# A change to a kernel

A Trainium2 kernel in raw Bass. Each change is traced through the code before it is run; then its result is given, and at the end why.

## The inputs

From the reference program:

~~~python
D_MODEL = 1024
BATCH = 1
SEQ = 512
DEPTH = 2
GRID_W = 64
CTX_LEN = 256
HEAD_DIM = 64
ATTN_DIM = D_MODEL // 2
N_Q_HEADS = ATTN_DIM // HEAD_DIM
N_KV_HEADS = N_Q_HEADS // 4
Q_PER_KV = N_Q_HEADS // N_KV_HEADS
KV_DIM = N_KV_HEADS * HEAD_DIM
GMLP_DIM = D_MODEL - ATTN_DIM
GMLP_GROUP_DIM = 128
N_GMLP_GROUPS = GMLP_DIM // GMLP_GROUP_DIM
CHUNK = 128
MIX_DIM = ATTN_DIM + GMLP_DIM
IN_DIM = ATTN_DIM + 2 * KV_DIM + 2 * GMLP_DIM
FF_DIM = 4 * D_MODEL
Q_BLOCK = 128
ROPE_THETA = 10000.0
EPS = 1e-6
N_MOD = 6
D_MIX = 1024
MLA_HEADS = 6
MLA_Q_RANK = 256
MLA_KV_RANK = 128
MLA_NOPE = 64
MLA_ROPE = 32
MLA_V = 64
POOL_WINDOWS = (2, 4, 8, 16)
POOL_GROUP = 64
POOL_WIDTH = POOL_GROUP * len(POOL_WINDOWS)
FOX_HEADS = 6
FOX_HEAD_DIM = 64
FOX_GATE_BIAS_INIT = 2.0
BLOCK_Q = 128
D_FF = 2816
IN_Q_A = MLA_Q_RANK
IN_KV_A = MLA_KV_RANK
IN_K_ROPE = MLA_ROPE
IN_POOL = POOL_WIDTH
IN_FOX_QKV = 3 * FOX_HEADS * FOX_HEAD_DIM
IN_FOX_F = FOX_HEADS
_drawn_inputs = setup_inputs
def setup_inputs(seed=0):
    out = dict(first_inputs(seed))
    for name, value in second_inputs(seed + 1).items():
        if name != "x":
            out[name + "_2"] = value
    return out
def setup_inputs(seed=0):
    import zlib
    import numpy as np
    out = dict(_drawn_inputs(seed))
    spreads = {}
    factors = {'ctx': 3.222,
     'norm1_g': 4.04,
     'q_norm_g': 8.0,
     'k_norm_g': 8.0,
     'gmlp_norm_g': 6.942,
     'b_spatial': 7.113,
     'norm2_g': 2.79,
     'ffn1_norm_2': 8.0,
     'mix_norm_2': 7.382,
     'q_a_norm_2': 8.0,
     'kv_a_norm_2': 21.626,
     'pool_scale_2': 8.0,
     'ffn2_norm_2': 8.0,
     'final_norm_2': 7.877}
    for name, (base, spread) in spreads.items():
        noise = np.random.default_rng([zlib.crc32(name.encode()), seed]).standard_normal(out[name].shape)
        drawn = base * np.exp(spread * noise) if base else spread * noise
        out[name] = __import__('jax').numpy.asarray(drawn.astype(out[name].dtype))
    for name, factor in factors.items():
        out[name] = (out[name] * factor).astype(out[name].dtype)
    return out
~~~

## The kernel

This version passes the check below. Parts that the changes do not touch are left out, as marked.

~~~python
import math
import numpy as np
import concourse.bass as bass
from concourse import mybir
F32 = mybir.dt.float32
F32R = mybir.dt.float32r
ALU = mybir.AluOpType
ACT = mybir.ActivationFunctionType
AX = mybir.AxisListType
P = 128
D = 1024
KD = D // P
T = 512
C = 256
TT = T // P
# ... lines 16 to 79 left out
def build_program(nc, a, out):
    from contextlib import ExitStack
    ctx = ExitStack()
    with ctx:
# ... lines 84 to 149 left out
        def zt(i, s="lat"):
            if s == "lat":
                return z[:, i * T:(i + 1) * T]
            return z[:, 14 * T + i * C:14 * T + (i + 1) * C]
# ... lines 154 to 178 left out
        class Stage:
            def __init__(self, kind, counts, chunks=0, **spec):
                self.kind, self.spec = kind, spec
# ... lines 182 to 187 left out
            def __getattr__(self, n):
                return self.spec[n]
# ... lines 190 to 200 left out
        for l in range(L):
# ... lines 202 to 214 left out
            for s in more[::-1]:
# ... lines 216 to 220 left out
                Stage("attention", dict(s_ready=U, s_max=U, p_exp=U, p_inv=U, p_norm=U, p_turned=groups, q_his=n_prep, q_los=n_prep,
                                        pt_act=groups // 2, pt_dve=groups // 2, pv_done=U, ao_copied=8,
                                        ao_hi=4, ao_lo=4, gm_hi=4 * len(more) * (s == "lat"), gm_lo=4 * len(more) * (s == "lat")),
                      first=True, s=s, l=l, nq=nq, heads=8, qk=heads_qk, last_keys=s == more[-1],
# ... lines 225 to 236 left out
        for l in range(L):
# ... lines 238 to 241 left out
            for part in ("ffn1", "mix", "ffn2"):
                if part == "mix":
# ... lines 244 to 249 left out
                    mixer = z2.spec["mixer"] = stages[-1]
                    U = 12 * TT
                    Stage("attention", dict(s_ready=U, s_max=U, p_exp=U, p_inv=U, p_norm=U, p_turned=U, q_his=22, q_los=22, sel_done=6, o_zero=2, c_rows=2, c_lo=2, pt_act=U,
                                            pv_done=U, ao_copied=12, ao_hi=6, ao_lo=6),
                          first=False, s="lat", l=l, nq=TT, heads=12, mixer=mixer)
# ... lines 255 to 275 left out
        def kt_of(st):
            return st.spec.get("kt", KD)
# ... lines 278 to 288 left out
        def feed(st, blocks, per_chunk):
            first = len(feed_pieces)
# ... lines 291 to 295 left out
            for c, n in enumerate(per_chunk):
                feed_of[id(st), c] = range(first, first + n)
                first += n
            assert first == len(feed_pieces)
        later = [(1, b) for b in range(12)]
        for st in stages:
# ... lines 302 to 307 left out
            elif st.kind in ("linear_sqrelu", "linear_r") and st.l == 0 and later and st.spec.get("src", "w_ff2") == "w_ff2":
# ... lines 309 to 350 left out
        def q_sums(b, sets, i0, i1):
            nt = TT + CT * ("ctx" in sets)
            return bank(b)[:, 0:8 * nt].rearrange("p (t h) -> p t h", h=8)[:, :, 2 * i0:2 * i1]
        def q_scales(sets, i0, i1):
            nt = TT + CT * ("ctx" in sets)
            return rq[:, 0:nt, 2 * i0:2 * i1]
# ... lines 357 to 375 left out
        def att_p(st, u, n):
            if st.first:
                return scr[:, (7424, 8192, 3584)[u % 3]:(7424, 8192, 3584)[u % 3] + n]
            return (scr[:, 8064:8576], scr[:, 8576:9088], zt(0), zt(1))[u % 4][:, 0:n]
        def att_pt(st, u, c0, c1):
            p0 = (8960 + 768 * (u % 3)) if st.first else 9088 + 512 * (u % 3)
            return scr[:, p0 + c0:p0 + c1]
        def att_out(st, n):
            p0 = 0 if st.first else 11136
# ... lines 385 to 395 left out
        def n_keys(st, qt):
            if st.first:
# ... lines 398 to 410 left out
        def on_act(st, i):
            return i % 2 == 0 if st.first else True
        def copies(st, i, act):
            return sum(on_act(st, j) == act for j in range(i))
        def lag(st):
            return 2 if st.first else 3
        def s_slot(st, u, n):
            b = 2 * (u % 2) if st.first else u % 4
            return ps[:, b * BANK:b * BANK + n]
        def s_depth(st):
            return 2 if st.first else 4
        def prepares(st, u):
            hd, qt = unit(st, u)
            if st.first:
# ... lines 425 to 458 left out
        def out_tile(st, hd):
            if st.first:
                return hd // 2
            return hd // 2 if hd < MLA_H else 5 + (hd - MLA_H) // 2
        with nc.Block() as block:
            @block.sync
            def _(sp):
                def load_chunk(st, c, slot, kt, src):
# ... lines 467 to 470 left out
                    dst = w_raw[:, slot, 0:kt * P].rearrange("p (k m) -> p k m", m=P)[:, :, off:off + width]
                    sp.dma_start(dst, src).then_inc(w_loaded[slot], 16)
# ... lines 473 to 620 left out
            def _(pe):
                def products(dst, wslot, kt, hi, lo, n, before=None):
                    for k in range(kt):
# ... lines 624 to 627 left out
                        nc.tensor.matmul(dst, wl, hi[:, k, 0:n], start=(k == 0), stop=False)
                        nc.tensor.matmul(dst, wh, lo[:, k, 0:n], start=False, stop=False)
                        mm = nc.tensor.matmul(dst, wh, hi[:, k, 0:n], start=False, stop=(k == kt - 1))
                    return mm
                def norm_sum(st, banks):
                    pe.wait_ge(S["sumsq"], st.at("sumsq", 0))
                    for s in st.sets:
                        mm = nc.tensor.matmul(bank(banks[s], W[s]), konst[:, K_AVG_D:K_AVG_D + P],
                                              sq_sum2 if st.spec.get("block2", True) else sq_sum[s], start=True, stop=True)
# ... lines 637 to 689 left out
                for st in stages:
# ... lines 691 to 699 left out
                    elif st.kind == "mod":
                        def turn_x(i0, i1):
                            for i in range(i0, i1):
# ... lines 703 to 742 left out
                    elif st.kind == "linear_z":
# ... lines 744 to 765 left out
                        def q_squares(b, i0, i1):
                            for s in st.more:
                                for t in range(W[s] // P):
                                    for i in range(i0, i1):
# ... lines 770 to 921 left out
                    elif st.kind == "linear_glu":
# ... lines 923 to 925 left out
                        first = st.group == 0
                        run_linear(st, free, up_banks, {"lat": st.x}, inputs="h_lo" if first else None, sums=first)
# ... lines 928 to 940 left out
                    elif st.kind == "attention":
                        if st.first:
# ... lines 943 to 958 left out
                        def scores(u):
# ... lines 960 to 963 left out
                            dst = s_slot(st, u, n)
                            if st.first and u == 1:
# ... lines 966 to 968 left out
                            if st.first:
                                if qt == 0:
                                    pe.wait_ge(S["q_los"], st.at("q_los", hd))
                                    pe.wait_ge(S["k_los"], st.qk.at("k_los", 2 + 2 * (hd // 4)))
                                q = q_hl[:, hd % 2, qt * P:(qt + 1) * P]
                                for c0 in range(0, n, BANK):
                                    c1 = min(n, c0 + BANK)
                                    nc.tensor.matmul(dst[:, c0:c1], q, k_hi[:, hd // 4, c0:c1], start=True, stop=False)
                                    mm = nc.tensor.matmul(dst[:, c0:c1], q, k_lo[hd // 4][:, c0:c1], start=False, stop=True)
                            else:
# ... lines 979 to 989 left out
                                nc.tensor.matmul(dst, ql[0:r1, t0:t1], kh[0:r1, 0:n], start=True, stop=False)
                                nc.tensor.matmul(dst, qh[0:r1, t0:t1], kl[0:r1, 0:n], start=False, stop=False)
                                nc.tensor.matmul(dst, qh[0:r1, t0:t1], kh[0:r1, 0:n], start=False, stop=False)
                                mm = nc.tensor.matmul(dst[:, n - P:n], ident_r[:], mask_r[:], start=False, stop=True)
# ... lines 994 to 1008 left out
                        def values(v):
# ... lines 1010 to 1015 left out
                            if st.first and v == 0:
# ... lines 1017 to 1021 left out
                            for kt in range(nk):
                                if st.first:
# ... lines 1024 to 1051 left out
            def _(act):
                def split(g, slot, kt, width=None):
# ... lines 1054 to 1058 left out
                    turn = turns(g, slot)
                    act.wait_ge(w_loaded[slot], turn)
# ... lines 1061 to 1064 left out
                def root(dst, src):
                    return nc.scalar.activation(dst, src, ACT.Sqrt, bias=eps_col[:, 0:1])
# ... lines 1067 to 1074 left out
                def hi_copy(dst, src, bias=None):
                    if bias is None:
                        return nc.scalar.activation(dst, src, ACT.Copy)
                    return nc.scalar.activation(dst, src, ACT.Identity, bias=bias)
                def prepare(qk, s, hd):
                    if s == "lat":
                        act.wait_ge(S["q_fin"], qk.at("q_fin", 2 + hd // 2))
                    else:
                        act.wait_ge(S["z_taken"], qk.at("z_taken", 11 + hd // 2))
# ... lines 1084 to 1092 left out
                def take_out(st, hd):
# ... lines 1094 to 1098 left out
                    v = 64 * (hd // 4) if st.first else r
# ... lines 1100 to 1104 left out
                for st in stages:
                    if st.kind == "setup":
# ... lines 1107 to 1115 left out
                        for i in range(2 * (TT + CT)):
                            act.wait_ge(S["x_turned"], i + 1)
                            t, k0 = i // 2, 4 * (i % 2)
                            dst = x_lat[:, k0:k0 + 4, t * P:(t + 1) * P] if t < TT else \
                                x_ctx[:, k0:k0 + 4, (t - TT) * P:(t - TT + 1) * P]
                            nc.scalar.activation(dst, bank(i % 4).rearrange("p (j t) -> p j t", j=4), ACT.Copy
# ... lines 1122 to 1186 left out
                    elif st.kind == "linear_z":
# ... lines 1188 to 1243 left out
                        for i0, i1, b in ((0, 3, 2), (3, 4, 6)):
                            act.wait_ge(S["q_ms"], st.at("q_ms", 1 + i0 // 3))
                            root(q_scales(st.more, i0, i1), q_sums(b, st.more, i0, i1)).then_inc(S["q_root"], 1)
# ... lines 1247 to 1254 left out
                    elif st.kind == "linear_sqrelu":
                        def pair(c, nkt):
                            for s in range(2):
# ... lines 1258 to 1265 left out
                                for name in st.sets:
                                    dst = m1h_lat if name == "lat" else m1h_ctx
                                    o = hi_copy(dst[:, tile_ds(c + s), :].rearrange("p a t -> p (a t)"), ff_t[name][s])
# ... lines 1269 to 1286 left out
                    elif st.kind == "attention":
# ... lines 1288 to 1290 left out
                        for u in range(U + lag(st) + 3):
# ... lines 1292 to 1298 left out
                            if u < U:
# ... lines 1300 to 1305 left out
                                nc.scalar.activation(att_p(st, u, n), s_slot(st, u, n), ACT.Exp, bias=nmax[:, i:i + 1],
                                                     scale=q_scale(st, u) if st.first else 1.0,
# ... lines 1308 to 1311 left out
                            if st.first and u >= 3 and u % 2 and u // 2 <= len(st.gm):
                                s2, g = st.gm[u // 2 - 1]
                                hi_copy(HH[s2][:, 4 + g, :], zt(6 + g, s2)).then_inc(S["gm_hi"], 1)
                            if not st.first and u == 6:
# ... lines 1316 to 1318 left out
                            if u < U and prepares(st, u):
                                if st.first:
                                    prepare(st.qk, *prepares(st, u))
# ... lines 1322 to 1330 left out
            def _(dve):
# ... lines 1332 to 1389 left out
                def low(dst, src, hi):
                    return nc.vector.tensor_tensor(dst, src, hi.bitcast(F32), ALU.subtract)
# ... lines 1392 to 1404 left out
                def lower_k(qk, kv):
                    own = slice(64 * kv, 64 * kv + 64)
                    dve.wait_ge(S["k_his"], qk.at("k_his", 2 * kv + 2))
# ... lines 1408 to 1410 left out
                for st in stages:
# ... lines 1412 to 1433 left out
                            if m:
                                link(nc.vector.tensor_tensor(sq_tmp["ctx"], x_ctx[:, m, :], x_ctx[:, m, :], ALU.mult))
                                o = nc.vector.tensor_tensor(sq_sum["ctx"], sq_sum["ctx"], sq_tmp["ctx"], ALU.add)
                            else:
                                o = nc.vector.tensor_tensor(sq_sum["ctx"], x_ctx[:, 0, :], x_ctx[:, 0, :], ALU.mult)
                            if m < KD - 1:
                                link(o)
                        o.then_inc(S["sumsq"], 1)
                        for n in range(1, 4):
                            take_rows(n)
                    elif st.kind == "mod":
                        pass
                    elif st.kind == "norm":
                        add_biases()
                        dve.wait_ge(S["root_ready"], st.at("root_ready", 1))
                        for s in st.sets:
                            rs = rstd2 if st.block2 else norm_rs[s]
                            o = nc.vector.reciprocal(rs, rs)
                        o.then_inc(S["rstd_ready"], 1)
                        dve.wait_ge(S["rstd_ready"], st.at("rstd_ready", 1))
                        if st.chunk0 == 0:
                            for g in range(2):
                                split(g, g, KD)
                            dve.wait_ge(S["mod_turned"], 1)
                            link(nc.vector.tensor_tensor(modv[:, 0, 0:16, :], bank(2, 32).rearrange("p (m c) -> p m c", c=2),
                                                         bmod[:, 0:16].unsqueeze(2).to_broadcast([P, 16, 2]), ALU.add))
                            gain(0, 0, 2).then_inc(S["madd"], 1)
                            dve.wait_ge(S["madd"], 1)
                        items = [(m, s) for s in st.sets for m in range(KD)]
                        def lower(i):
                            m, s = items[i]
                            dve.wait_ge(S["h_hi"], st.at("h_hi", i + 1))
                            nc.vector.scalar_tensor_tensor(HL[s][:, m, :], norm_tmp[i % 2][:, 0:W[s]], st.b_col(s, m),
                                                           HH[s][:, m, :].bitcast(F32), ALU.add, ALU.subtract
                                                           ).then_inc(S["h_lo"], 1)
                        for i, (m, s) in enumerate(items):
                            if st.to_h:
                                if i >= 2:
                                    dve.wait_ge(S["h_lo"], st.at("h_lo", i - 1))
                                nc.vector.scalar_tensor_tensor(norm_tmp[i % 2][:, 0:W[s]], X[s][:, m, :], st.a_col(s, m),
                                                               norm_rs[s], ALU.mult, ALU.mult).then_inc(S["norm_t"], 1)
                                if i >= 1:
                                    lower(i - 1)
                            else:
                                nc.vector.scalar_tensor_tensor(X[s][:, m, :], X[s][:, m, :], st.a_col(s, m),
                                                               rstd2, ALU.mult, ALU.mult).then_inc(S["y_ready"], 1)
                        if st.to_h:
                            lower(len(items) - 1)
                    elif st.kind == "linear_z":
                        add_biases()
                        def g_stats(j, first, last):
                            tiles = g_tiles(j, st.more)
                            for n in range(first, last):
                                g, s, t = tiles[n]
                                o = nc.vector.bn_stats(stats[:, n, :], g_bank(g, s)[:, t * P:(t + 1) * P])
                            link(o)
                            for n in range(first, last):
                                o = nc.vector.bn_aggr(mv[:, n, :], stats[:, n, :])
                            link(o)
                            if last == len(tiles):
                                nc.vector.tensor_scalar(grs[:, 0:last, :], mv[:, 0:last, 1:2], EPS, None, ALU.add
                                                        ).then_inc(S["g_var"], 1)
                        def g_rstd(j):
                            n = len(g_tiles(j, st.more))
                            dve.wait_ge(S["g_root"], st.at("g_root", j + 1))
                            link(nc.vector.reciprocal(grs[:, 0:n, :], grs[:, 0:n, :]))
                            nc.vector.scalar_tensor_tensor(gmu[:, 0:n, :], mv[:, 0:n, 0:1], -1.0, grs[:, 0:n, :], ALU.mult, ALU.mult
                                                           ).then_inc(S["g_rs"], 1)
                        def gated(j):
                            dve.wait_ge(S["g_mixed"], st.at("g_mixed", j + 1))
                            dve.wait_ge(S["z_taken"], st.at("z_taken", 8 + 2 * j))
                            for g in (2 * j, 2 * j + 1):
                                for s in st.more:
                                    nt = W[s] // P
                                    o = nc.vector.scalar_tensor_tensor(
                                        zt(10 + g, s).rearrange("p (t c) -> p t c", t=nt),
                                        g_bank(g, s).rearrange("p (t c) -> p t c", t=nt),
                                        pc[:, R_GM + 4 * st.l + g:R_GM + 4 * st.l + g + 1],
                                        ws_bias[:, g:g + 1, :].to_broadcast([P, nt, P]), ALU.mult, ALU.add)
                                link(o)
                                for s in st.more:
                                    o = nc.vector.tensor_tensor(zt(6 + g, s), zt(10 + g, s), zt(6 + g, s), ALU.mult)
                                o.then_inc(S["gm_t"], 1)
                        def turn(i, n, dst):
                            dve.wait_ge(S["q_rot"], st.at("q_rot", n + 1))
                            if n:
                                dve.wait_ge(S["q_fin"], st.at("q_fin", n))
                            link(nc.vector.tensor_tensor(rope_tmp, bank(7), rope[:, 1, :], ALU.mult))
                            link(nc.vector.tensor_tensor(zt(i), zt(i), rope[:, 0, :], ALU.mult))
                            nc.vector.tensor_tensor(dst, zt(i), rope_tmp, ALU.add).then_inc(S["q_fin"], 1)
                        def modulation_done(n, b):
                            if feeds(st):
                                due.append((feed_ends[id(st)][n], b))
                                add_biases()
                        half = len(g_tiles(0, st.more)) // 2
                        for c in range(st.chunks):
                            add_pieces(st, c)
                            split(st.chunk0 + c + 2, c % 2, KD if c < 12 else next_kt(st))
                            if c == 4:
                                dve.wait_ge(S["k_root"], st.at("k_root", 1))
                                nc.vector.reciprocal(k_rs["lat"], k_rs["lat"])
                                nc.vector.reciprocal(k_rs["ctx"], k_rs["ctx"]).then_inc(S["k_rs"], 1)
                                dve.wait_ge(S["k_rs"], st.at("k_rs", 1))
                                gk = pc[:, R_QK + 2 + st.l:R_QK + 3 + st.l]
                                nc.vector.scalar_tensor_tensor(zt(4), zt(4), gk, k_rs["lat"], ALU.mult, ALU.mult
                                                               ).then_inc(S["k_n"], 1)
                                nc.vector.scalar_tensor_tensor(k_part("ctx"), zt(4, "ctx"), gk, k_rs["ctx"], ALU.mult, ALU.mult
                                                               ).then_inc(S["k_n"], 1)
                                modulation_done(0, 7)
                            if c == 5:
                                dve.wait_ge(S["rope_loaded"], 16)
                                dve.wait_ge(S["g_turned"], st.at("g_turned", 1))
                                g_stats(0, 0, half)
                            if c == 6:
                                g_stats(0, half, 2 * half)
                                turn(4, 0, k_part("lat"))
                            if c == 7:
                                g_rstd(0)
                                modulation_done(1, 7)
                            if c == 8:
                                dve.wait_ge(S["ws_loaded"], st.at("ws_loaded", 80))
                                gated(0)
                            if c == 9:
                                modulation_done(2, 7)
                                dve.wait_ge(S["g_turned"], st.at("g_turned", 2))
                                g_stats(1, 0, half)
                                lower_k(st, 0)
                            if c == 10:
                                g_stats(1, half, 2 * half)
                            if c == 11:
                                g_rstd(1)
                                turn(0, 1, zt(0))
                            if c == 12:
                                gated(1)
# ... lines 1568 to 1580 stand in the diff
                        mx = st.mixer
                        u2 = z[:, 3 * T:5 * T].rearrange("p (j t) -> p j t", j=2)
                        ft = zt(15)[0:FOX_H, :]
                        def normed(k, r, rs):
                            nc.vector.scalar_tensor_tensor(zt(k), zt(k), pc[:, r:r + 1], rs, ALU.mult, ALU.mult
                                                           ).then_inc(S["mla_n"], 1)
                        def rope_query(hd):
                            if hd:
                                dve.wait_ge(S["mla_qf"], mx.at("mla_qf", hd))
                            else:
                                dve.wait_ge(S["mla_kr"], mx.at("mla_kr", 1))
                            dve.wait_ge(S["mla_q"], mx.at("mla_q", hd + 1))
                            b = bank(2 + hd % 2)
                            link(nc.vector.scalar_tensor_tensor(mla_tb[64:96, :], b[96:128, :], Q_SCALE2, rope[96:128, 1, :],
                                                                ALU.mult, ALU.mult))
                            x = mla_qt[hd][64:96, :]
                            link(nc.vector.scalar_tensor_tensor(x, b[64:96, :], Q_SCALE2, rope[64:96, 0, :], ALU.mult, ALU.mult))
                            nc.vector.tensor_tensor(x, x, mla_tb[64:96, :], ALU.add).then_inc(S["mla_qf"], 1)
                        def pool_out(j):
                            dve.wait_ge(S["pool_y"], mx.at("pool_y", j + 1))
                            r = R_PS + 2 * st.l + j
                            nc.vector.tensor_scalar(zt(3 + j), bank(5 + j), pc[:, r:r + 1], None, ALU.mult
                                                    ).then_inc(S["pool_t"], 1)
                        for c in range(st.chunks):
                            split(st.chunk0 + c + 2, c % 2, KD, z2_width(st, c + 2))
                            if c < len(Z2_TILES):
                                dve.wait_ge(S["chunk_done"], st.chunk0 + c + 1)
                                t = Z2_TILES[c]
                                if 5 <= t < 8:
                                    nc.vector.scalar_tensor_tensor(zt(t), bank(c % 2), HD ** -0.5, rstd2, ALU.mult, ALU.mult
                                                                   ).then_inc(S["z_taken"], 1)
                                else:
                                    nc.vector.tensor_tensor(zt(t), bank(c % 2), rstd2, ALU.mult).then_inc(S["z_taken"], 1)
                            else:
                                nc.vector.memset(marks[:, 0:1], 0.0).then_inc(S["z_taken"], 1)
                            if c == 3:
                                dve.wait_ge(S["z_taken"], st.at("z_taken", 4))
                                fb = pc[0:FOX_H, R_FB + st.l:R_FB + st.l + 1]
                                link(nc.vector.tensor_scalar(ft, zt(14)[0:FOX_H, :], fb, None, ALU.add))
                                link(nc.vector.tensor_scalar(fox_t[0], ft, -1.0, None, ALU.mult))
                                nc.vector.tensor_tensor(fox_t[1], fox_t[0], ft, ALU.min).then_inc(S["fox_a"], 1)
                                dve.wait_ge(S["fox_a"], mx.at("fox_a", 1))
                                link(nc.vector.tensor_scalar(fox_t[0], ft, 0.0, None, ALU.min))
                            if c == 4:
                                dve.wait_ge(S["mla_root"], mx.at("mla_root", 1))
                                link(nc.vector.reciprocal(mla_rs[1], mla_rs[1]))
                                normed(2, R_KVA + st.l, mla_rs[1])
                            if c == 5:
                                dve.wait_ge(S["rope_loaded"], 32)
                                x = zt(14)[64:96, :]
                                link(nc.vector.tensor_tensor(mla_tb[64:96, :], zt(14)[96:128, :], rope[96:128, 1, :], ALU.mult))
                                link(nc.vector.tensor_tensor(x, x, rope[64:96, 0, :], ALU.mult))
                                nc.vector.tensor_tensor(x, x, mla_tb[64:96, :], ALU.add).then_inc(S["mla_kr"], 1)
                            if c == 6:
                                dve.wait_ge(S["mla_root"], mx.at("mla_root", 2))
                                link(nc.vector.reciprocal(mla_rs[0], mla_rs[0]))
                                for k in range(2):
                                    normed(k, R_QA + 2 * st.l + k, mla_rs[0])
                            if c == 8:
                                rope_query(0)
                            if c == 9:
                                rope_query(1)
                                for j in range(2):
                                    dve.wait_ge(S["pool_s"], mx.at("pool_s", 1))
                                    link(nc.vector.scalar_tensor_tensor(pool_a[:, j, 16:T], pool_a[:, j, 16:T],
                                                                        pool_k[:, 32 + j:33 + j], u2[:, j, 16:T], ALU.mult,
                                                                        ALU.subtract))
                                    link(nc.vector.tensor_tensor(u2[:, j, 0:16], pool_b[:, j, 0:16], u2[:, j, 0:16], ALU.subtract))
                                    nc.vector.tensor_copy(u2[:, j, 16:T], pool_a[:, j, 16:T]).then_inc(S["pool_m"], 1)
                            if c == 10:
                                rope_query(2)
                                dve.wait_ge(S["fox_e"], mx.at("fox_e", 2))
                                link(nc.vector.tensor_tensor(fox_t[0], fox_t[3], fox_t[0], ALU.subtract))
                                nc.vector.tensor_tensor_scan(ft, rope[0:FOX_H, 0, :], fox_t[0], 0.0, ALU.mult, ALU.add
                                                             ).then_inc(S["fox_c"], 1)
                            if c == 11:
                                rope_query(3)
                                pool_out(0)
                            if c == 12:
                                rope_query(4)
# ... lines 1661 to 1704 left out
                                for name in st.sets:
                                    o = nc.vector.tensor_tensor(ff_t[name][s], ff_r[name][s], ff_r[name][s], ALU.mult)
                                o.then_inc(S["t_ready"], 1)
                                dve.wait_ge(S["mid_hi"], c + (st.at("mid_hi", 0) + s + 1))
                                for name in st.sets:
                                    hi, lo = (m1h_lat, m1l_lat) if name == "lat" else (m1h_ctx, m1l_ctx)
                                    o = low(lo[:, tile_ds(c + s), :].rearrange("p a t -> p (a t)"), ff_t[name][s],
                                            hi[:, tile_ds(c + s), :].rearrange("p a t -> p (a t)"))
                                o.then_inc(S["mid_lo"], 1)
                        if feeds(st):
                            for c in range(0, 8, 2):
                                pair(c, KD if c < 6 else next_kt(st))
                            due.extend(zip(feed_ends[id(st)], (0, 4)))
                        else:
                            chunk_pairs(dve, st, pair)
                    elif st.kind == "linear_glu":
                        if st.group == 0:
                            deferred_rstd(st)
                        def pair(i, nkt):
                            g0 = i * 2 + st.chunk0
                            split(g0 + 2, 0, nkt)
                            dve.wait_ge(S["chunk_done"], g0 + 1)
                            dve.wait_ge(S["silu_ready"], i + st.at("silu_ready", 0))
                            nc.vector.tensor_tensor(glu_gate, bank(0), rstd2, ALU.mult).then_inc(S["gate_taken"], 1)
                            split(g0 + 3, 1, nkt)
                            dve.wait_ge(S["chunk_done"], g0 + 2)
                            nc.vector.tensor_tensor(glu_up, bank(1), rstd2, ALU.mult).then_inc(S["up_taken"], 1)
                            dve.wait_ge(S["up_taken"], i + st.at("up_taken", 1))
                            dve.wait_ge(S["silu_ready"], i + st.at("silu_ready", 1))
                            dve.wait_ge(S["mid_lo"], i + st.at("mid_lo", 0))
                            nc.vector.tensor_tensor(glu_t, glu_up, glu_silu, ALU.mult).then_inc(S["t_ready"], 1)
                            dve.wait_ge(S["mid_hi"], i + st.at("mid_hi", 1))
                            low(tile_of(m2l, i), glu_t, tile_of(m2h, i)).then_inc(S["mid_lo"], 1)
                        with dve.Fori(0, FG - 1) as i:
                            pair(i, KD)
                        pair(FG - 1, next_kt(st))
                    elif st.kind == "attention":
                        U = st.heads * st.nq
                        groups = all_groups(st)
                        n_prep = 0
                        def lower_out(hd):
                            if hd % 2 == 1:
                                dve.wait_ge(S["ao_hi"], st.at("ao_hi", hd // 2 + 1))
                                low(HL[st.s][:, out_tile(st, hd), :], att_out(st, st.nq * P), HH[st.s][:, out_tile(st, hd), :]
                                    ).then_inc(S["ao_lo"], 1)
                        for u in range(U + lag(st) + 3):
                            if u < U:
                                n = n_keys(st, unit(st, u)[1])
                                i = u % (lag(st) + 1)
                                dve.wait_ge(S["s_ready"], st.at("s_ready", u + 1))
                                o = nc.vector.tensor_reduce(nmax[:, i:i + 1], s_slot(st, u, n), AX.X, ALU.max, negate=True)
                                if st.first:
                                    if u == 0:
                                        dve.wait_ge(S["q_rs"], st.at("q_rs", 0))
                                    link(o)
                                    o = nc.vector.tensor_tensor(nmax[:, i:i + 1], nmax[:, i:i + 1], q_scale(st, u), ALU.mult)
                                o.then_inc(S["s_max"], 1)
                            if 1 <= u <= U:
                                v = u - 1
                                i = v % (lag(st) + 1)
                                dve.wait_ge(S["p_exp"], st.at("p_exp", u))
                                nc.vector.reciprocal(rinv[:, i:i + 1], rsum[:, i:i + 1]).then_inc(S["p_inv"], 1)
                            for i, (v, kts) in enumerate(groups):
                                if v == u - lag(st) and not on_act(st, i):
                                    dve.wait_ge(S["p_turned"], st.at("p_turned", i + 1))
                                    if v >= 3:
                                        dve.wait_ge(S["pv_done"], st.at("pv_done", v - 2))
                                    nc.vector.tensor_copy(pt_dst(st, v, kts), pt_src(i, kts)).then_inc(S["pt_dve"], 1)
                            if st.first and u >= 4 and u % 2 == 0 and u // 2 - 1 <= len(st.gm):
                                s2, g = st.gm[u // 2 - 2]
                                dve.wait_ge(S["gm_hi"], st.at("gm_hi", u // 2 - 1))
                                low(HL[s2][:, 4 + g, :], zt(6 + g, s2), HH[s2][:, 4 + g, :]).then_inc(S["gm_lo"], 1)
                            if not st.first and u == 7:
                                for j in range(2):
                                    dve.wait_ge(S["pool_hi"], st.mixer.at("pool_hi", j + 1))
                                    low(hl_lat[:, 3 + j, :], zt(3 + j), hh_lat[:, 3 + j, :]).then_inc(S["pool_lo"], 1)
                            if u < U and prepares(st, u):
                                if st.first:
                                    n_prep += 1
                                    prepare(st.at("q_his", n_prep), *prepares(st, u))
# ... lines 1785 to 1790 stand in the diff
                            if 0 <= v < U - 1 and unit(st, v)[1] == st.nq - 1:
                                lower_out(unit(st, v)[0])
                        lower_out(st.heads - 1)
            @block.gpsimd
            def _(pool):
                chain = [0]
                def link(ins):
                    chain[0] += 1
                    ins.then_inc(S["pool_chain"], 1)
                    pool.wait_ge(S["pool_chain"], chain[0])
                def sum_squares(m, sets, sq_sum=sq_sum, sq_tmp=sq_tmp):
                    for s in sets:
                        if m == 0:
                            o = nc.gpsimd.tensor_tensor(sq_sum[s], X[s][:, 0, :], X[s][:, 0, :], ALU.mult)
                            continue
                        link(nc.gpsimd.tensor_tensor(sq_tmp[s], X[s][:, m, :], X[s][:, m, :], ALU.mult))
                        o = nc.gpsimd.tensor_tensor(sq_sum[s], sq_sum[s], sq_tmp[s], ALU.add)
                    return o
                nc.gpsimd.memset(z[:, 6 * D:6 * D + P], 0.0).then_inc(S["rows_zero"], 1)
                nc.gpsimd.memset(hh_lat[:, 0, :].bitcast(F32), 0.0).then_inc(S["warm_zero"], 1)
                nc.gpsimd.memset(marks[:, 3:4], 0.0).then_inc(S["z_taken"], 2)
                nc.gpsimd.memset(marks[:, 4:5], 0.0).then_inc(S["gate_taken"], 1)
                nc.gpsimd.memset(marks[:, 5:6], 0.0).then_inc(S["up_taken"], 1)
                nc.gpsimd.memset(marks[:, 6:7], 0.0).then_inc(S["silu_ready"], 1)
                nc.gpsimd.memset(marks[:, 7:8], 0.0).then_inc(S["h_lo"], 1)
                pool.wait_ge(S["x_copied"], 2 * TT)
                for m in range(KD):
                    o = sum_squares(m, ("lat",))
                    if m < KD - 1:
                        link(o)
                o.then_inc(S["sumsq"], 1)
                for st in stages:
                    if st.kind == "linear_r" and st.final:
                        for m in range(KD):
                            pool.wait_ge(S["r_taken"], st.at("r_taken", m + 1))
                            if st.block2:
                                o = sum_squares(m, st.sets, {"lat": sq_sum2}, {"lat": sq_tmp2})
                            else:
                                o = sum_squares(m, st.sets)
                            if m < KD - 1:
                                link(o)
                        o.then_inc(S["sumsq"], 1)
                    elif st.kind == "attention":
                        for v in range(st.heads * st.nq):
                            n = n_keys(st, unit(st, v)[1])
                            i = v % (lag(st) + 1)
                            pr = att_p(st, v, n)
                            pool.wait_ge(S["p_inv"], st.at("p_inv", v + 1))
                            nc.gpsimd.tensor_scalar(pr, pr, rinv[:, i:i + 1], 0.0, ALU.mult, ALU.add).then_inc(S["p_norm"], 1)
                            if not st.first and v + 2 < st.heads * st.nq and (prepares(st, v + 2) or 0) >= MLA_H:
                                f = prepares(st, v + 2) - MLA_H
                                o, (qh, ql, kh, kl) = bias_rows(MLA_H + f)
                                pool.wait_ge(S["p_norm"], st.at("p_norm", v + 1))
                                if f < 2:
                                    nc.gpsimd.memset(ql.bitcast(F32), 0.0)
                                    nc.gpsimd.memset(kl.bitcast(F32), 0.0)
                                    nc.gpsimd.memset(kh.bitcast(F32), 0.0).then_inc(S["o_zero"], 1)
                                nc.gpsimd.tensor_copy(qh, sel_b[o:o + 64, f:f + 1].to_broadcast([64, T])
                                                      ).then_inc(S["sel_done"], 1)
                                pool.wait_ge(S["sel_done"], st.at("sel_done", f + 1))
                    elif st.kind == "linear_z2":
                        pool.wait_ge(S["chunk_done"], st.chunk0)
                        nc.gpsimd.memset(pool_bd.rearrange("p j m -> p (j m)"), 0.0).then_inc(S["bd_zero"], 1)
                        u2 = z[:, 3 * T:5 * T].rearrange("p (j t) -> p j t", j=2)
                        def shifted(dst, src, w):
                            link(nc.gpsimd.tensor_copy(dst[:, :, 0:w], src[:, :, 0:w]))
                            link(nc.gpsimd.tensor_tensor(dst[:, :, w:T], src[:, :, w:T], src[:, :, 0:T - w], ALU.add))
                        pool.wait_ge(S["z_taken"], st.at("z_taken", 6))
                        shifted(pool_a, u2, 1)
                        shifted(pool_b, pool_a, 2)
                        shifted(pool_a[:, 1:2, :], pool_b[:, 1:2, :], 4)
                        link(nc.gpsimd.tensor_copy(pool_a[64:128, 0:1, :], pool_b[64:128, 0:1, :]))
                        shifted(pool_b[64:128, 1:2, :], pool_a[64:128, 1:2, :], 8)
                        link(nc.gpsimd.tensor_copy(pool_a[64:128, 1:2, :], pool_b[64:128, 1:2, :]))
                        nc.gpsimd.tensor_tensor(pool_b[:, :, 0:16], pool_a[:, :, 0:16],
                                                pool_k[:, 0:32].rearrange("p (j t) -> p j t", j=2), ALU.mult
                                                ).then_inc(S["pool_s"], 1)
_INS = ["x", "c", "ctx", "c_ctx", "w_mod", "b_mod", "norm1_g", "w_in", "q_norm_g", "k_norm_g", "gmlp_norm_g",
        "w_spatial", "b_spatial", "w_out", "norm2_g", "w_ff1", "w_ff2", "ffn1_norm_2", "ffn1_w_gu_2",
        "ffn1_w_down_2", "mix_norm_2", "w_in_2", "q_a_norm_2", "w_q_b_2", "kv_a_norm_2", "w_kv_b_2", "pool_w_2",
# ... lines 1871 to 1886 left out
~~~

## The check

Each version is built for the chip and then run in the instruction-level simulator with its race detector on. The run must end, and the outputs must be finite and agree with the reference within bounds. A version can fail by a data race, a semaphore race, a deadlock, NaN or inf, wrong values, a read of memory that it has not written, or a refusal by the build. The simulator fills memory that was never written with NaN and refuses most reads of bytes that still belong to an earlier tile. The race detector takes semaphore waits and drains, with what follows from them, as order. Queue order serves between TensorE's matmuls and transposes, except in the row-tile case below; on another engine it does not order a compute instruction's write after an earlier compute instruction's read, whatever the distance. It also counts as data races, when nothing orders them, two engines on one PSUM bank and 32-partition quadrant, reads included; two matmuls from different row tiles of one tiling mode into one bank and quadrant; and two Pool instructions in which different Q7 cores both read or both write the same 16 partitions, the cores being counted from each operand's start partition. A wait on an engine's compute instruction covers its earlier compute instructions. Most reads of SBUF or PSUM bytes last written under another tensor's name are refused, padding included.

## Change 1, to the kernel above

~~~diff
--- before.py
+++ after.py
@@ -1568,13 +1568,12 @@
                                 turn(1, 2, zt(1))
                             if c == 13:
                                 turn(2, 3, zt(2))
+                                st.spec["turn"] = turn
                                 prepare(st.at("q_his", 1), "ctx" if "ctx" in st.more else "lat", 0)
                         for i0, i1 in ((0, 3), (3, 4)):
                             dve.wait_ge(S["q_root"], st.at("q_root", 1 + i0 // 3))
                             x = q_scales(st.more, i0, i1)
                             nc.vector.reciprocal(x, x).then_inc(S["q_rs"], 1)
-                            if i0 == 0:
-                                turn(3, 4, zt(3))
                         modulation_done(3, 3)
                     elif st.kind == "linear_z2":
                         deferred_rstd(st)
@@ -1785,6 +1784,8 @@
                                 else:
                                     n_prep += 2
                                     prepare2(st, st.at("q_his", n_prep - 1), prepares(st, u))
+                            if st.first and st.last_keys and u == 1:
+                                st.qk.turn(3, 4, zt(3))
                             if st.first and st.last_keys and u == 2:
                                 lower_k(st.qk, 1)
                             v = u - lag(st) - 3
~~~

### Trace

1. Hunks, in order.
 - Hunk 1a (`c == 13` of `linear_z` on the Vector queue): stores the closure `turn` in `st.spec["turn"]`. No memory is touched.
 - Hunk 1b (after the `q_root` wait): drops `turn(3, 4, zt(3))`. That call waits on `q_rot` and `q_fin`, reads `bank(7)`, `rope` and `zt(3)`, writes `rope_tmp` and `zt(3)`, and increments `q_fin`.
 - Hunk 2 (first-block attention, `last_keys`, `u == 1`): calls `st.qk.turn(3, 4, zt(3))`, so the same accesses occur later.

2. Hunk 1a: does the store and lookup work? `Stage.__getattr__` returns `self.spec[n]`, so `st.qk.turn` yields the stored function, not a bound method, and the arguments are `i=3, n=4, dst=zt(3)`. `st.qk` comes from `qk=heads_qk`, whose assignment is left out; `lower_k(st.qk, 1)` with `qk.at("k_his", ...)` shows that it is the `linear_z` stage. The lookup closes.

3. Is the call made once per `linear_z`? Attention stages are made by `for s in more[::-1]`, with `last_keys=s == more[-1]`. The first attention stage after `linear_z` therefore has `last_keys`, and one call per layer follows. The count of `q_fin` increments is kept at five (`n` = 0 to 4).

4. Who needs `q_fin` 5? On ScalarE, `prepare` waits `qk.at("q_fin", 2 + hd // 2)` for `lat`: heads 0 and 1 need 2, heads 6 and 7 need 5. For `ctx` it waits on `z_taken`. At `u == 1` only early heads have been prepared, so no circular need appears from moving the call alone.

5. Which values does the moved call wait for? The body is unchanged: `dve.wait_ge(S["q_rot"], st.at("q_rot", n + 1))` and then `dve.wait_ge(S["q_fin"], st.at("q_fin", n))`. `turn` takes no stage argument, and `st` has no default binding. It is the loop variable of `for st in stages:` in the Vector function, so Python looks it up when `turn` runs. Question: which stage is it at the new call? The loop has moved on, so `st` is the attention stage, although the function was fetched from `st.qk`. In the old place `st` was still the `linear_z` stage.

6. What does `at` return on the attention stage? Its body is left out (lines 190 to 200), but printed uses fix the meaning. The attention branch waits `st.at("q_rs", 0)` to cover the `q_rs` increments of the preceding `linear_z`, and `q_rs` is not among the attention counts. `st.at("s_ready", u + 1)` counts from the start of the stage. So `at(name, k)` is the total declared before the stage plus k. `lower_k(qk, kv)` takes its stage as an argument for the same reason.

7. Numbers for layer 0. `linear_z` calls `turn` with n = 0 to 4, whose waits are `q_rot` 1 to 5; its declared count is left out, but at least five increments belong to it. On the attention stage the base is then at least 5, and `st.at("q_rot", 5)` is at least 10. The attention counts list neither `q_rot` nor `q_fin`. The wait needs five increments beyond the total before attention, and only the next `linear_z` could give them.

8. Can the next `linear_z` run meanwhile? On the Vector queue at `u == 0`, `s_max` 1 is given; at `u == 1`, `s_max` 2 and `p_inv` 1. Then the queue stops at the `q_rot` wait. `s_max` 3 comes only from the `u == 2` trip. ScalarE writes `att_p` for unit 2 with `bias=nmax[:, i:i + 1]`, which depends on it, so `p_exp` 3 is not reached. The GpSimd loop waits `p_inv` 2, given at `u == 2`. TensorE has two score slots (`s_depth` 2) and needs normalised probabilities for later units, so it cannot complete attention and reach layer 1. In layer 1 no later `linear_z` exists. The wait is never met. Even were it passed, `q_fin` would be asked for base 4 or more plus 4 while this call itself supplies the fifth.

9. Remaining places. `bank(7)` in attention: whether TensorE's values or transposes reuse it before the moved read depends on lines 1017 to 1021, left out; the read lies behind the blocked wait and never issues. `rope_tmp` and `zt(3)` accesses lie behind it too. Operands are unchanged and legal: one PSUM input, the rest SBUF. `modulation_done(3, 3)` still runs inside `linear_z`, with `st` correct.

10. Weighing. The late-bound `st` turns the wait into one for five `q_rot` increments that no stage able to run makes. This happens on every schedule, in the first attention stage of layer 0. Any conflict on bank 7 from this read stands behind it. The forecast is a hang with the Vector queue at the `q_rot` wait and the other engines starved behind `s_max`.

Verdict before the run: it deadlocks (chance of passing: 3 in 100).

### Result

The version deadlocked.

~~~text
DeadlockException: Deadlock detected!
simulate(): machine quiescent with 24 timeline(s) still parked — deadlock:
  core 0 I-12145: parked on SemWait { wait: SyncWait { sync_type: semaphore, id: 156, ant_name: Some("s_max"), wait_mode: sem_ge_imm, wait_value: Some(3), wait_reg: None }, receive_overhead_ns: 8 }
  core 0 I-16180: parked on SemWait { wait: SyncWait { sync_type: semaphore, id: 147, ant_name: Some("q_rot"), wait_mode: sem_ge_imm, wait_value: Some(10), wait_reg: None }, receive_overhead_ns: 11 }
  core 0 I-202: parked on SemWait { wait: SyncWait { sync_type: semaphore, id: 152, ant_name: Some("q_los"), wait_mode: sem_ge_imm, wait_value: Some(9), wait_reg: None }, receive_overhead_ns: 0 }
  core 0 I-21331: parked on SemWait { wait: SyncWait { sync_type: semaphore, id: 158, ant_name: Some("p_inv"), wait_mode: sem_ge_imm, wait_value: Some(2), wait_reg: None }, receive_overhead_ns: 35 }
[cut]
~~~

## Trying a fix

Step 5 found this fault, and step 7 its count: `q_rot` awaited at 10 by I-16180 is `st.at("q_rot", 5)` taken on the attention stage. The parked waits for `s_max` 3 and `p_inv` 2 are step 8's. `turn` must keep its own `linear_z` stage.

~~~diff
--- before.py
+++ after.py
@@ -1515,5 +1515,5 @@
                                     o = nc.vector.tensor_tensor(zt(6 + g, s), zt(10 + g, s), zt(6 + g, s), ALU.mult)
                                 o.then_inc(S["gm_t"], 1)
-                        def turn(i, n, dst):
+                        def turn(i, n, dst, st=st):
                             dve.wait_ge(S["q_rot"], st.at("q_rot", n + 1))
                             if n:
~~~

The default argument binds the `linear_z` stage, so both waits in `turn` use its totals and the moved call can finish. The risk is a second fault: `bank(7)` and `rope_tmp` are now used after `s_max` 2 and `p_inv` 1, which formerly came after the call. Left-out lines must hold TensorE and ScalarE off those places, likely by `q_fin`. That makes a pass only somewhat more likely than a data race. Chance of passing: 57 in 100.

The patched version passed the check.

The run confirms that binding the `linear_z` stage ends the deadlock and that the moved call, with `bank(7)` and `rope_tmp` used later, meets no race or wrong value in the simulator; the patched version was not run on a chip. The patch cures the fault and gives up nothing: the call stays at `u == 1`. The forecast's guess that `q_fin` likely guards those places rests on left-out lines and is not shown.

## Why change 1 failed

The deciding rule is Python's: a free variable of a nested function is looked up when the function runs, and fetching the function through `st.qk` binds nothing. It comes from the language and from `for st in stages:` in the code. Before the change, every call of `turn` ran while `st` was still its own `linear_z` stage.

A chip would hang as well: the debugging page of the Trainium skill names an unsatisfiable semaphore wait as a usual cause of hangs (not run).

The trace in hindsight. The forecast of a deadlock was right. Steps 5 and 7 decided it, and both hold. Step 8 derives the parked waits for `s_max` 3 and `p_inv` 2. Step 10's last sentence is too narrow where it puts the other engines behind `s_max`: GpSimd waits for `p_inv` 2, which the blocked Vector queue gives by itself at `u == 2`, and the message also shows a wait for `q_los` 9, which the trace did not name.

Step 6 inferred the meaning of `at` from printed uses, its body being left out; the printed target bears that reading out. Step 7's base of at least five turned out to be exactly five.

Step 9's doubt about `bank(7)` rested on left-out lines. The failing run does not reach that read; the patched version, which keeps the moved call, settles it for the checker only.

To carry over. When a nested function is stored and called from a later iteration of the loop that defined it, check which of its free names the loop rebinds, and recompute every semaphore target that uses them at the new call.
